# A change to a kernel

A Trainium2 kernel in Tile for eight cores. Each change is traced through the code before it is run; then its result is given, and at the end why.

## The inputs

From the reference program:

~~~python
D_MODEL = 1024
BATCH = 1
SEQ = 2048
DEPTH = 2
N_A_LAYERS = DEPTH // 2
N_B_LAYERS = DEPTH - N_A_LAYERS
CHUNK = 128
A_EXPAND = 2
A_WIDTH = A_EXPAND * D_MODEL
A_GROUPS = 16
A_GROUP_DIM = A_WIDTH // A_GROUPS
HEAD_DIM = 64
N_Q_HEADS = D_MODEL // HEAD_DIM
N_KV_HEADS = max(1, N_Q_HEADS // 8)
Q_PER_KV = N_Q_HEADS // N_KV_HEADS
B_WIDTH = N_Q_HEADS * HEAD_DIM
KV_WIDTH = N_KV_HEADS * HEAD_DIM
WINDOW = 128
ROPE_THETA = 10000.0
EPS = 1e-5
kernel_name = "yoco_gmlp_swa_sink_hybrid"
_drawn_inputs = setup_float32
def setup_float32(seed: int = 0) -> dict:
    key = jax.random.key(0)
    ks = jax.random.split(key, 20)
    f32 = jnp.float32
    nrm = lambda k, shp, sc: jax.random.normal(k, shp, f32) * sc
    return {
        "x": nrm(ks[0], (BATCH, SEQ, D_MODEL), 1.0),
        "a_norm_g": 1.0 + nrm(ks[1], (N_A_LAYERS, D_MODEL), 0.02),
        "a_w_in": nrm(ks[2], (N_A_LAYERS, D_MODEL, 3 * A_WIDTH), D_MODEL ** -0.5),
        "a_ln_g": 1.0 + nrm(ks[3], (N_A_LAYERS, A_WIDTH), 0.02),
        "a_ln_b": nrm(ks[4], (N_A_LAYERS, A_WIDTH), 0.02),
        "a_ws": nrm(ks[5], (N_A_LAYERS, A_GROUPS, CHUNK, CHUNK), 0.5 * CHUNK ** -0.5),
        "a_bs": 1.0 + nrm(ks[6], (N_A_LAYERS, A_GROUPS, CHUNK), 0.02),
        "a_w_out": nrm(ks[7], (N_A_LAYERS, A_WIDTH, D_MODEL), 0.5 * A_WIDTH ** -0.5),
        "kv_norm_g": 1.0 + nrm(ks[8], (D_MODEL,), 0.02),
        "w_kv": nrm(ks[9], (D_MODEL, 2 * KV_WIDTH), D_MODEL ** -0.5),
        "b_kv": nrm(ks[10], (2 * KV_WIDTH,), 0.02),
        "b_norm_g": 1.0 + nrm(ks[11], (N_B_LAYERS, D_MODEL), 0.02),
        "b_w_in": nrm(ks[12], (N_B_LAYERS, D_MODEL, 2 * B_WIDTH), D_MODEL ** -0.5),
        "b_bq": nrm(ks[13], (N_B_LAYERS, B_WIDTH), 0.02),
        "b_sinks": nrm(ks[14], (N_B_LAYERS, N_Q_HEADS), 1.0),
        "b_w_out": nrm(ks[15], (N_B_LAYERS, B_WIDTH, D_MODEL), B_WIDTH ** -0.5),
        "final_norm_g": 1.0 + nrm(ks[16], (D_MODEL,), 0.02),
    }
def setup_float32(seed=0):
    import zlib
    import numpy as np
    out = dict(_drawn_inputs(seed))
    spreads = {}
    factors = {'a_norm_g': 5.861,
     'a_ln_g': 8.0,
     'a_ln_b': 8.0,
     'a_bs': 8.0,
     'kv_norm_g': 8.0,
     'b_kv': 4.956,
     'b_norm_g': 8.0,
     'b_bq': 8.0,
     'b_sinks': 64.0,
     'final_norm_g': 8.179}
    for name, (base, spread) in spreads.items():
        noise = np.random.default_rng([zlib.crc32(name.encode()), seed]).standard_normal(out[name].shape)
        drawn = base * np.exp(spread * noise) if base else spread * noise
        out[name] = __import__('jax').numpy.asarray(drawn.astype(out[name].dtype))
    for name, factor in factors.items():
        out[name] = (out[name] * factor).astype(out[name].dtype)
    return out
def setup_inputs():
    return {k: jnp.asarray(v).astype(jnp.bfloat16) for k, v in setup_float32(0).items()}
~~~

## The kernel

This version passes the check below.

~~~python
import ml_dtypes
import numpy as np
from concourse import bass, mybir
from concourse.libnrt import PhysicalAddress, get_dma_mask_from_physical, logical_to_physical_core_id
BF = mybir.dt.bfloat16
F32 = mybir.dt.float32
ALU = mybir.AluOpType
ACT = mybir.ActivationFunctionType
AX = mybir.AxisListType
EPS = 1e-5
NEG = -1.0e30
def input_shard_spec():
    return {"x": (None, ("core_a", "core_b", "hbm"), None)}
def _tables():
    pos = np.arange(2048, dtype=np.float32)
    inv = (np.float32(10000.0) ** (-np.arange(0, 64, 2, dtype=np.float32) / np.float32(64))).astype(np.float32)
    ang = (pos[:, None] * inv[None, :]).astype(np.float32)
    cos, sin = np.cos(ang), np.sin(ang)
    t = np.concatenate([cos, cos, -sin, sin], axis=1).astype(np.float32)
    t = t.reshape(8, 2, 128, 128).transpose(0, 2, 1, 3).reshape(8, 128, 256)
    neg = np.zeros((8, 128, 1), np.float32)
    neg[0] = NEG / 64
    return np.ascontiguousarray(np.concatenate([t, neg], axis=2))
def _masks():
    p, f = np.arange(128)[:, None], np.arange(128)[None, :]
    mc, mp, ml = (f >= p), (f < p), (f <= p)
    m = np.concatenate([np.tile(mc, (1, 4)), np.tile(mp, (1, 4)), ml], axis=1)
    return np.ascontiguousarray(m.astype(ml_dtypes.bfloat16))
def kernel(tc, ins, outs):
    with tc.manual_schedule(engines={mybir.EngineType.PE, mybir.EngineType.Activation, mybir.EngineType.DVE}):
        _kernel(tc, ins, outs)
def _kernel(tc, ins, outs):
    nc = tc.nc
    out = outs[0]
    table = nc.inline_tensor(_tables(), name="rope_table")
    eye_t = nc.inline_tensor(np.eye(128, dtype=ml_dtypes.bfloat16), name="eye_table")
    mask_t = nc.inline_tensor(_masks(), name="mask_table")
    with tc.tile_pool(name="const", bufs=1) as cp, tc.tile_pool(name="work", bufs=2) as wk, \
            tc.tile_pool(name="wts", bufs=13) as wp, \
            tc.tile_pool(name="ps", bufs=1, space=bass.MemoryType.PSUM) as pp:
        def bank(i, shape, dt=F32):
            return pp.tile(shape, dt, tag=f"b{i}", name=f"ps{i}")
        ident = cp.tile([128, 128], BF, name="ident")
        nc.scalar.dma_start(ident[:], eye_t[:, :])
        gla = cp.tile([8, 128], BF, name="gla")
        x = cp.tile([128, 2, 1024], BF, name="x")
        nc.sync.dma_start(x[:, 0, :], ins["x"][0, 0:128, :])
        nc.sync.dma_start(gla[:], ins["a_norm_g"][0].rearrange("(k p) -> k p", p=128))
        nc.sync.dma_start(x[:, 1, :], ins["x"][0, 128:256, :])
        wv = ins["a_w_in"][0].rearrange("(k p) n -> p k n", p=128)
        def wload(view, k0, n0):
            t = wp.tile([128, 4, 512], BF, tag="w", name="w")
            nc.sync.dma_start(t[:], view[:, k0:k0 + 4, n0:n0 + 512])
            return t
        def wload_rows(view, f0):
            t = wp.tile([128, 2, 1024], BF, tag="w", name="wr")
            nc.sync.dma_start(t[:], view[:, f0:f0 + 2, :])
            return t
        Wv = []
        for nb in range(4):
            Wv.append([wload(wv, k0, 2048 + nb * 512) for k0 in (0, 4)])
            if nb == 1:
                ws = cp.tile([128, 16, 128], BF, name="ws", tag="T4a")
                nc.sync.dma_start(ws[:], ins["a_ws"][0].rearrange("g t s -> t g s"))
                bs_b = cp.tile([128, 2048], BF, name="bs_b", tag="T4c")
                nc.sync.dma_start(bs_b[:], ins["a_bs"][0].flatten().partition_broadcast(128))
        Wu, Wg = [], []
        for nb in range(4):
            Wg.append([wload(wv, k0, 4096 + nb * 512) for k0 in (0, 4)])
            Wu.append([wload(wv, k0, nb * 512) for k0 in (0, 4)])
        wov = ins["a_w_out"][0].rearrange("(k p) n -> p k n", p=128)
        Wo = [wload_rows(wov, f) for f in range(0, 16, 2)]
        wkv = cp.tile([128, 8, 256], BF, name="wkv")
        nc.sync.dma_start(wkv[:], ins["w_kv"][:].rearrange("(k p) n -> p k n", p=128))
        fg = cp.tile([128, 1024], BF, name="fg")
        nc.sync.dma_start(fg[:], ins["final_norm_g"][:].partition_broadcast(128))
        wbv = ins["b_w_in"][0].rearrange("(k p) n -> p k n", p=128)
        Wbq = [[wload(wbv, k0, nb * 512) for k0 in (0, 4)] for nb in range(2)]
        Wbg = [[wload(wbv, k0, 1024 + nb * 512) for k0 in (0, 4)] for nb in range(2)]
        wbo = ins["b_w_out"][0].rearrange("(k p) n -> p k n", p=128)
        Wbo = [wload_rows(wbo, f) for f in range(0, 8, 2)]
        masks = cp.tile([128, 1152], BF, name="masks")
        mc4 = masks[:, 0:512].rearrange("p (j f) -> p j f", j=4)
        mp4 = masks[:, 512:1024].rearrange("p (j f) -> p j f", j=4)
        mc = masks[:, 0:128]
        gl = cp.tile([48, 128], BF, name="gl")
        nc.gpsimd.dma_start(gl[16:32, :], ins["a_ln_g"][0].rearrange("(k p) -> k p", p=128))
        nc.gpsimd.dma_start(gl[32:48, :], ins["a_ln_b"][0].rearrange("(k p) -> k p", p=128))
        nc.gpsimd.dma_start(gl[0:8, :], ins["b_norm_g"][0].rearrange("(k p) -> k p", p=128))
        nc.gpsimd.dma_start(gl[8:16, :], ins["kv_norm_g"][:].rearrange("(k p) -> k p", p=128))
        nc.gpsimd.dma_start(masks[:], mask_t[:, :])
        bqr = cp.tile([1, 1024], BF, name="bqr")
        nc.gpsimd.dma_start(bqr[:], ins["b_bq"][:])
        bkvr = cp.tile([1, 256], BF, name="bkvr")
        nc.gpsimd.dma_start(bkvr[:], ins["b_kv"][:].rearrange("(o n) -> o n", o=1))
        sk = cp.tile([128, 16], BF, name="sk")
        nc.gpsimd.dma_start(sk[:], ins["b_sinks"][0].partition_broadcast(128))
        tab = cp.tile([128, 257], F32, name="tab")
        pid = nc.gpsimd.partition_id()
        nc.gpsimd.dma_start(tab[:], table[bass.ds(pid, 1), :, :].rearrange("o p n -> (o p) n"))
        mhalf = cp.tile([128, 1], F32, name="mhalf")
        nc.vector.memset(mhalf[:], -0.5)
        ones = cp.tile([128, 512], BF, name="ones")
        nc.vector.memset(ones[:], 1.0)
        ones_f = cp.tile([128, 128], F32, name="ones_f")
        nc.vector.memset(ones_f[:], 1.0)
        warm = bank(7, [128, 512])
        silu_table = cp.tile([128, 1], F32, name="silu_table")
        nc.scalar.activation(silu_table[:], mhalf[:], ACT.Silu)
        for _ in range(5):
            nc.tensor.matmul(warm[:], ones[:, 0:128], ones[:], start=True, stop=True)
        def pow_rs(dst, src, scale):
            t = wk.tile([128, 1], F32, tag="pw", name="pw")
            nc.vector.tensor_scalar(t[:], src, scale, EPS, ALU.mult, ALU.add)
            nc.gpsimd.tensor_tensor(dst, t[:], mhalf[:], ALU.pow)
        ga_ps = bank(6, [128, 8], BF)
        nc.tensor.transpose(ga_ps[:], gla[:], ident[0:8, 0:8])
        ag = cp.tile([128, 8], F32, name="ag")
        nc.vector.tensor_copy(ag[:], ga_ps[:])
        ident_f = cp.tile([128, 128], F32, name="ident_f")
        xT = cp.tile([128, 8, 256], BF, name="xT", tag="T4d")
        rx = cp.tile([128, 2], F32, name="rx")
        ssx = [wk.tile([128, 1], F32, tag="ss", name="ss") for c in range(2)]
        for c in range(2):
            junk = wk.tile([128, 1024], BF, tag="junk", name="junk", bufs=1)
            nc.scalar.activation(junk[:], x[:, c, :], ACT.Square, accum_out=ssx[c][:])
            for hh in range(2):
                tp = bank(c * 2 + hh, [128, 4, 128], BF)
                for k in range(4):
                    kk = hh * 4 + k
                    nc.tensor.transpose(tp[:, k, :], x[:, c, kk * 128:(kk + 1) * 128], ident[:])
                nc.vector.tensor_tensor(xT[:, hh * 4:hh * 4 + 4, c * 128:(c + 1) * 128], tp[:], ag[:, hh * 4:hh * 4 + 4].unsqueeze(2).to_broadcast([128, 4, 128]), ALU.mult)
        vraw_ = cp.tile([128, 2, 2048], F32, name="vraw", tag="T16")
        vraw = [vraw_[:, c, :] for c in range(2)]
        vst = [cp.tile([128, 4, 6], F32, name=f"vst{c}") for c in range(2)]
        vh_ = cp.tile([128, 2, 2048], BF, name="vh", tag="T8b")
        vh = [vh_[:, c, :] for c in range(2)]
        wsT = cp.tile([128, 16, 128], BF, name="wsT", tag="T4b")
        Cc = cp.tile([128, 16, 128], F32, name="Cc", tag="T8a")
        rx2 = cp.tile([128, 2], F32, name="rx2")
        rb = cp.tile([128, 256], F32, name="rb")
        gt = cp.tile([128, 48], F32, name="gt")
        gt32 = cp.tile([128, 16], F32, name="gt32")
        def vblock(nb):
            pss = [bank(4 + c if nb == 0 else nb * 2 % 4 + c, [128, 512]) for c in range(2)]
            for kh in ((0, 8),) if nb else ((0, 4), (4, 8)):
                for c in range(2):
                    for k in range(*kh):
                        nc.tensor.matmul(pss[c][:], xT[:, k, c * 128:(c + 1) * 128], Wv[nb][k // 4][:, k % 4, :], start=(k == 0), stop=(k == 7))
            for c in range(2):
                nc.scalar.copy(vraw[c][:, nb * 512:(nb + 1) * 512], pss[c][:])
                nc.vector.bn_stats(vst[c][:, nb, :], pss[c][:])
        vblock(0)
        for c in range(2):
            pow_rs(rx[:, c:c + 1], ssx[c][:], 1.0 / 1024)
        nc.vector.tensor_copy(ident_f[:], ident[:])
        nc.vector.tensor_tensor(rx2[:], rx[:], rx[:], ALU.mult)
        dgs = []
        for c in range(2):
            dg = wk.tile([128, 128], F32, tag="dg", name="dg")
            nc.vector.tensor_scalar(dg[:], ident_f[:], rx[:, c:c + 1], None, ALU.mult)
            dgs.append(dg)
        vblock(1)
        rb_ps = bank(7, [128, 256])
        for c in range(2):
            nc.tensor.matmul(rb_ps[:, c * 128:(c + 1) * 128], ones_f[:], dgs[c][:], start=True, stop=True)
        nc.scalar.copy(rb[:], rb_ps[:])
        gt_ps = bank(6, [128, 48], BF)
        nc.tensor.transpose(gt_ps[:], gl[:], ident[0:48, 0:48])
        nc.vector.tensor_copy(gt[:], gt_ps[:])
        lng, lnb = gt[:, 16:32], gt[:, 32:48]
        nc.vector.tensor_scalar(gt32[:], gt[:, 0:16], 32.0, None, ALU.mult)
        bg, kvg = gt32[:, 0:8], gt32[:, 8:16]
        for h in range(2):
            tp = bank(4 + h, [128, 8, 128], BF)
            for g in range(8):
                nc.tensor.transpose(tp[:, g, :], ws[:, h * 8 + g, :], ident[:])
            nc.vector.tensor_tensor(wsT[:, h * 8:h * 8 + 8, :], tp[:], mc.unsqueeze(1).to_broadcast([128, 8, 128]), ALU.mult)
        vblock(2)
        rss = {}
        for q in range(4):
            rss[q] = bank(4 + q, [128, 4, 128])
            nc.tensor.matmul(rss[q][:].rearrange("p a b -> p (a b)"), ones[:, 0:128], wsT[:, q * 4:q * 4 + 4, :].rearrange("p a b -> p (a b)"), start=True, stop=True)
        def make_cc(q):
            for g in range(4):
                gi = q * 4 + g
                nc.vector.scalar_tensor_tensor(Cc[:, gi, :], rss[q][:, g, :], lnb[:, gi:gi + 1], bs_b[:, gi * 128:(gi + 1) * 128], ALU.mult, ALU.add)
        for q in range(3):
            make_cc(q)
        vblock(3)
        mv = cp.tile([128, 2, 2], F32, name="mv")
        for c in range(2):
            nc.vector.bn_aggr(mv[:, c, :], vst[c][:].rearrange("p a b -> p (a b)"))
        sv_ = cp.tile([128, 2], F32, name="sv_")
        nc.vector.tensor_tensor(sv_[:], mv[:, :, 1], rx2[:], ALU.mult)
        nc.vector.tensor_scalar(sv_[:], sv_[:], EPS, None, ALU.add)
        rv = cp.tile([128, 2], F32, name="rv")
        nc.gpsimd.tensor_tensor(rv[:], sv_[:], mhalf[:].to_broadcast([128, 2]), ALU.pow)
        sc_ = cp.tile([128, 2], F32, name="sc_")
        nm = cp.tile([128, 1], F32, name="nm")
        def make_vh():
            nc.vector.tensor_tensor(sc_[:], rv[:], rx[:], ALU.mult)
            nc.vector.tensor_scalar(nm[:], mv[:, 1, 0:1], sc_[:, 1:2], -1.0, ALU.mult, ALU.mult)
            nc.vector.tensor_scalar(vh[0][:], vraw[0][:], mv[:, 0, 0:1], sc_[:, 0:1], ALU.subtract, ALU.mult)
            nc.scalar.activation(vh[1][:], vraw[1][:], ACT.Identity, bias=nm[:], scale=sc_[:, 1:2])
        yT = cp.tile([128, 16, 256], BF, name="yT", tag="T8c")
        uss = {}
        LAG = 3
        for i in range(16 + LAG):
            if i < 16:
                nb, co = i // 4, (i % 4) * 128
                ps_u, ps_g = bank(i % 2, [128, 256]), bank(2 + i % 2, [128, 256])
                for k in range(8):
                    nc.tensor.matmul(ps_g[:], Wg[nb][k // 4][:, k % 4, co:co + 128], xT[:, k, :], start=(k == 0), stop=(k == 7))
                for k in range(8):
                    nc.tensor.matmul(ps_u[:], Wu[nb][k // 4][:, k % 4, co:co + 128], xT[:, k, :], start=(k == 0), stop=(k == 7))
                gs = wk.tile([128, 256], F32, tag="gs", name="gs")
                nc.vector.tensor_tensor(gs[:], ps_g[:], rb[:], ALU.mult)
                sl = wk.tile([128, 256], F32, tag="sl", name="sl")
                nc.scalar.activation(sl[:], gs[:], ACT.Silu)
                us = wk.tile([128, 256], F32, tag="us", name="us", bufs=4)
                nc.vector.tensor_tensor(us[:], ps_u[:], sl[:], ALU.mult)
                uss[i] = us
                if i == 0:
                    make_vh()
                if i == 1:
                    make_cc(3)
            m = i - LAG
            if m >= 0:
                ps_s = bank(4 + (m + 2) % 4 if m < 14 else 4 + m % 2, [128, 256])
                for c in range(2):
                    nc.tensor.matmul(ps_s[:, c * 128:(c + 1) * 128], vh[c][:, m * 128:(m + 1) * 128], wsT[:, m, :], start=True, stop=True)
                s2 = wk.tile([128, 2, 128], F32, tag="s2", name="s2")
                nc.vector.scalar_tensor_tensor(s2[:], ps_s[:].rearrange("p (c t) -> p c t", c=2), lng[:, m:m + 1], Cc[:, m, :].unsqueeze(1).to_broadcast([128, 2, 128]), ALU.mult, ALU.add)
                s3 = wk.tile([128, 256], F32, tag="s3", name="s3", bufs=2)
                nc.gpsimd.tensor_tensor(s3[:], uss[m][:], rb[:], ALU.mult)
                nc.vector.tensor_tensor(yT[:, m, :], s2[:].rearrange("p c t -> p (c t)"), s3[:], ALU.mult)
        mli = cp.tile([128, 4, 128], mybir.dt.int32, name="mli")
        nc.vector.tensor_copy(mli[:], masks[:, 1024:1152].unsqueeze(1).to_broadcast([128, 4, 128]))
        skn = cp.tile([128, 16], F32, name="skn")
        for n in range(2):
            for hf in range(2):
                nc.vector.tensor_scalar(skn[:, n * 8 + hf * 4:n * 8 + hf * 4 + 4], sk[:, n * 8:n * 8 + 8].rearrange("p (j h) -> p h j", h=2)[:, hf, :], -1.0, None, ALU.mult)
        negr = cp.tile([128, 128], BF, name="negr")
        nc.vector.tensor_scalar(negr[:], ones[:, 0:128], tab[:, 256:257], None, ALU.mult)
        fg32 = cp.tile([128, 1024], F32, name="fg32", tag="T4e")
        nc.gpsimd.tensor_scalar(fg32[:], fg[:], 32.0, None, ALU.mult)
        hres = [cp.tile([128, 1024], F32, name=f"hres{c}") for c in range(2)]
        hsp = cp.tile([128, 4, 1024], BF, name="hsp", tag="T8b")
        hhi, hlo = [hsp[:, c, :] for c in range(2)], [hsp[:, 2 + c, :] for c in range(2)]
        hTk_ = cp.tile([128, 2, 8, 128], BF, name="hTk", tag="T4a")
        hTb_ = cp.tile([128, 2, 8, 128], BF, name="hTb", tag="T4b")
        hTk, hTb = [hTk_[:, c] for c in range(2)], [hTb_[:, c] for c in range(2)]
        def rnorm32(dst, pss, base, hr, after_first=None):
            s_ = [wk.tile([128, 1], F32, tag=f"ss{n}", name="ss") for n in range(2)]
            for n in range(2):
                sl_ = slice(n * 512, n * 512 + 512)
                nc.vector.tensor_tensor(hr[:, sl_], pss[n][:], base[:, sl_], ALU.add)
                junk = wk.tile([128, 512], BF, tag="junk2", name="junk2")
                nc.scalar.activation(junk[:], hr[:, sl_], ACT.Square, accum_out=s_[n][:])
                if n == 0 and after_first is not None:
                    after_first()
            t = wk.tile([128, 1], F32, tag="pw", name="pw")
            nc.vector.tensor_scalar(t[:], s_[0][:], s_[1][:], 1024 * EPS, ALU.add, ALU.add)
            nc.gpsimd.tensor_tensor(dst, t[:], mhalf[:], ALU.pow)
        def wa_mm(c, pss, f0, f1):
            for f in range(f0, f1):
                for n in range(2):
                    nc.tensor.matmul(pss[n][:], yT[:, f, c * 128:(c + 1) * 128], Wo[f // 2][:, f % 2, n * 512:(n + 1) * 512], start=(f == 0), stop=(f == 15))
        rhs_ = {}
        def hchain_a(c, pss):
            rhs_[c] = wk.tile([128, 1], F32, tag="rh", name="r")
            rnorm32(rhs_[c][:], pss, x[:, c, :], hres[c])
        def hchain_b(c):
            r = rhs_[c]
            for n in range(2):
                sl_ = slice(n * 512, n * 512 + 512)
                nc.scalar.activation(hhi[c][:, sl_], hres[c][:, sl_], ACT.Copy, scale=r[:])
                nc.vector.scalar_tensor_tensor(hlo[c][:, sl_], hres[c][:, sl_], r[:], hhi[c][:, sl_], ALU.mult, ALU.subtract)
        def transpose_h(c, k_first):
            for q in range(2):
                tp = bank(q, [128, 4, 128])
                for k in range(4):
                    kk = (q * 4 + k) * 128
                    nc.tensor.matmul(tp[:, k, :], hhi[c][:, kk:kk + 128], ident[:], start=True, stop=False)
                    nc.tensor.matmul(tp[:, k, :], hlo[c][:, kk:kk + 128], ident[:], start=False, stop=True)
                sl_ = slice(q * 4, q * 4 + 4)
                for which in ("kb" if k_first else "bk"):
                    if which == "b":
                        nc.vector.tensor_tensor(hTb[c][:, sl_, :], tp[:], bg[:, sl_].unsqueeze(2).to_broadcast([128, 4, 128]), ALU.mult)
                    else:
                        for k in range(4):
                            nc.scalar.activation(hTk[c][:, q * 4 + k, :], tp[:, k, :], ACT.Copy, scale=kvg[:, q * 4 + k:q * 4 + k + 1])
        kvb = [cp.tile([128, 384], BF, name=f"kvb{i}") for i in range(3)]
        def rope(dst_a, dst_b, ps, n, c):
            cosb = tab[:, c * 128:c * 128 + 64].unsqueeze(1).to_broadcast([128, n, 64])
            p3 = ps.rearrange("p (h d) -> p h d", d=64)
            b3 = dst_b.rearrange("p (h d) -> p h d", d=64)
            nc.vector.tensor_tensor(dst_a.rearrange("p (h d) -> p h d", d=64), p3, cosb, ALU.mult)
            for hf in range(2):
                s_ = tab[:, c * 128 + 64 + hf * 32:c * 128 + 96 + hf * 32].unsqueeze(1).to_broadcast([128, n, 32])
                nc.vector.tensor_tensor(b3[:, :, hf * 32:hf * 32 + 32], p3[:, :, (1 - hf) * 32:(2 - hf) * 32], s_, ALU.mult)
        krs = {}
        def kv_mm(c):
            ps = bank(2, [128, 256])
            for k in range(8):
                nc.tensor.matmul(ps[:], hTk[c][:, k, :], wkv[:, k, :], start=(k == 0), stop=False)
            nc.tensor.matmul(ps[:], ones[0:1, 0:128], bkvr[:], start=False, stop=True)
            nc.scalar.copy(kvb[1 + c][:, 256:384], ps[:, 128:256])
            krs[c] = ps
        def k_rope(c):
            ps = krs[c]
            ra = wk.tile([128, 128], F32, tag="ka", name="ra")
            rb_ = wk.tile([128, 128], F32, tag="kb", name="rb_")
            rope(ra[:], rb_[:], ps[:, 0:128], 2, c)
            kr = wk.tile([128, 2, 2, 64], BF, tag="kr", name="kr")
            for d in range(2):
                nc.vector.tensor_tensor(kr[:, :, d, :], ra[:].rearrange("p (h d) -> p h d", d=64), rb_[:].rearrange("p (h d) -> p h d", d=64), ALU.add)
            krs[c] = kr
        def k_tr(c):
            tp = bank(3, [128, 2, 128], BF)
            for h in range(2):
                nc.tensor.transpose(tp[:, h, :], krs[c][:, h, :, :].rearrange("p a b -> p (a b)"), ident[:])
            nc.scalar.copy(kvb[1 + c][:, 0:256], tp[:].rearrange("p a b -> p (a b)"))
        sg_ = cp.tile([128, 2, 1024], F32, name="sg", tag="T8a")
        sg = [sg_[:, c] for c in range(2)]
        def gate(c, n):
            ps = bank(6 + n, [128, 512])
            for k in range(8):
                nc.tensor.matmul(ps[:], hTb[c][:, k, :], Wbg[n][k // 4][:, k % 4, :], start=(k == 0), stop=(k == 7))
            nc.scalar.activation(sg[c][:, n * 512:(n + 1) * 512], ps[:], ACT.Silu)
        qT_ = cp.tile([128, 4, 4, 128], BF, name="qT", tag="T4c")
        qT = [[qT_[:, 2 * c + n] for n in range(2)] for c in range(2)]
        qrs = {}
        def q_mm(c, n):
            ps = bank(6 + n, [128, 512])
            for k in range(8):
                nc.tensor.matmul(ps[:], hTb[c][:, k, :], Wbq[n][k // 4][:, k % 4, :], start=(k == 0), stop=False)
            nc.tensor.matmul(ps[:], ones[0:1, 0:128], bqr[:, n * 512:(n + 1) * 512], start=False, stop=True)
            qrs[c, n] = ps
        def q_rope(c, n):
            ps = qrs[c, n]
            a = wk.tile([128, 512], F32, tag="qa", name="qa")
            b = wk.tile([128, 512], F32, tag="qb", name="qb")
            rope(a[:], b[:], ps[:], 8, c)
            qr = wk.tile([128, 512], BF, tag="qr", name="qr")
            nc.gpsimd.tensor_tensor(qr[:], a[:], b[:], ALU.add)
            qrs[c, n] = qr
        def q_tr(c, n, bk):
            tp = bank(bk, [128, 4, 128], BF)
            for j in range(4):
                nc.tensor.transpose(tp[:, j, :], qrs[c, n][:, j * 128:(j + 1) * 128], ident[:])
            nc.scalar.copy(qT[c][n][:], tp[:])
        yy = cp.tile([128, 4, 1024], BF, name="yy", tag="T8c")
        yB = [yy[:, c] for c in range(2)]
        units = [(c, n, hf) for c in (1, 0) for n in range(2) for hf in range(2)]
        st = {}
        def hs(t, n, hf):
            return t[:, n * 512:(n + 1) * 512].rearrange("p (j h d) -> p h j d", h=2, d=64)[:, hf, :, :]
        def scores(u):
            c, n, hf = units[u]
            prev, cur = kvb[c], kvb[c + 1]
            rows = slice(hf * 64, hf * 64 + 64)
            b0 = u % 2 * 2
            pps, cps = bank(b0, [128, 4, 128]), bank(b0 + 1, [128, 4, 128])
            for j in range(4):
                if c == 0:
                    nc.tensor.matmul(pps[:, j, :], ones[rows, 0:128], negr[rows, 0:128], start=True, stop=False)
                nc.tensor.matmul(pps[:, j, :], qT[c][n][rows, j, :], prev[rows, n * 128:(n + 1) * 128], start=(c != 0), stop=True)
            for j in range(4):
                nc.tensor.matmul(cps[:, j, :], qT[c][n][rows, j, :], cur[rows, n * 128:(n + 1) * 128], start=True, stop=True)
            st[u] = dict(pps=pps, cps=cps)
        def select(u):
            s = st[u]
            nc.vector.copy_predicated(s["pps"][:].rearrange("p a b -> p (a b)"), mli[:].rearrange("p a b -> p (a b)"), s["cps"][:].rearrange("p a b -> p (a b)"))
        def rowmax(u):
            s = st[u]
            s["mx"] = wk.tile([128, 4], F32, tag="mx", name="mx")
            nc.vector.reduce_max(s["mx"][:], s["pps"][:], AX.X)
        def negmax(u):
            c, n, hf = units[u]
            s = st[u]
            s0 = n * 8 + hf * 4
            nb = wk.tile([128, 4], F32, tag="nb", name="nb")
            nc.vector.scalar_tensor_tensor(nb[:], s["mx"][:], -0.125, skn[:, s0:s0 + 4], ALU.mult, ALU.min)
            es = wk.tile([128, 4], F32, tag="es", name="es")
            nc.gpsimd.tensor_tensor(es[:], nb[:], skn[:, s0:s0 + 4], ALU.subtract)
            s["nb"], s["es"] = nb, es
        def exps(u):
            c, n, hf = units[u]
            s = st[u]
            P = wk.tile([128, 4, 128], BF, tag="P", name="P")
            dn = wk.tile([128, 4], F32, tag="dn", name="dn")
            for j in range(4):
                nc.scalar.activation(P[:, j, :], s["pps"][:, j, :], ACT.Exp, bias=s["nb"][:, j:j + 1], scale=0.125, accum_out=dn[:, j:j + 1])
            nc.scalar.activation(s["es"][:], s["es"][:], ACT.Exp)
            den = wk.tile([128, 4], F32, tag="den", name="den")
            nc.gpsimd.tensor_tensor(den[:], dn[:], s["es"][:], ALU.add)
            s["P"], s["den"] = P, den
        def p_tr(u):
            c, n, hf = units[u]
            s = st[u]
            tp = bank(4, [128, 4, 128], BF)
            for j in range(4):
                nc.tensor.transpose(tp[:, j, :], s["P"][:, j, :], ident[:])
            pr = wk.tile([128, 4, 128], BF, tag="pr", name="pr")
            nc.scalar.copy(pr[:], tp[:])
            s["pr"] = pr
        def recip(u):
            c, n, hf = units[u]
            s = st[u]
            den = s["den"]
            nc.vector.reciprocal(den[:], den[:])
            sd = wk.tile([128, 4, 64], F32, tag="sd", name="sd")
            nc.gpsimd.tensor_tensor(sd[:], hs(sg[c], n, hf), den[:].unsqueeze(2).to_broadcast([128, 4, 64]), ALU.mult)
            s["sd"] = sd
        def pmask(u):
            s = st[u]
            pr = s["pr"]
            pTc = wk.tile([128, 4, 128], BF, tag="pTc", name="pTc")
            pTp = wk.tile([128, 4, 128], BF, tag="pTp", name="pTp")
            nc.vector.tensor_tensor(pTc[:], pr[:], mc4, ALU.mult)
            nc.vector.tensor_tensor(pTp[:], pr[:], mp4, ALU.mult)
            s["pTc"], s["pTp"] = pTc, pTp
        def pv(u):
            c, n, hf = units[u]
            s = st[u]
            vp = kvb[c][:, 256 + n * 64:256 + n * 64 + 64]
            vc = kvb[c + 1][:, 256 + n * 64:256 + n * 64 + 64]
            o = bank(5, [128, 4, 64])
            for j in range(4):
                nc.tensor.matmul(o[:, j, :], s["pTp"][:, j, :], vp, start=True, stop=False)
                nc.tensor.matmul(o[:, j, :], s["pTc"][:, j, :], vc, start=False, stop=True)
            s["o"] = o
        def y_out(u):
            c, n, hf = units[u]
            s = st[u]
            nc.vector.tensor_tensor(hs(yB[c], n, hf), s["o"][:], s["sd"][:], ALU.mult)
        yBT = [yy[:, 2 + c].rearrange("p (k r) -> p k r", k=8) for c in range(2)]
        fo_ = cp.tile([128, 2, 1024], BF, name="fo", tag="T4d")
        fo = [fo_[:, c] for c in range(2)]
        def y_tr(c, n):
            tp = bank(4, [128, 4, 128], BF)
            for k in range(4):
                kk = (n * 4 + k) * 128
                nc.tensor.transpose(tp[:, k, :], yB[c][:, kk:kk + 128], ident[:])
            nc.scalar.copy(yBT[c][:, n * 4:n * 4 + 4, :], tp[:])
        def wb_mm(c, n, ps, k0, k1):
            for k in range(k0, k1):
                nc.tensor.matmul(ps[:], yBT[c][:, k, :], Wbo[k // 2][:, k % 2, n * 512:(n + 1) * 512], start=(k == 0), stop=(k == 7))
        fin = {}
        def final_a(c, pss):
            h2 = wk.tile([128, 1024], F32, tag="h2", name="h2", bufs=1)
            r = wk.tile([128, 1], F32, tag="rh", name="r")
            h2g = wk.tile([128, 512], F32, tag="h2g", name="h2g", bufs=1)
            rnorm32(r[:], pss, hres[c], h2, lambda: nc.gpsimd.tensor_tensor(h2g[:], h2[:, 0:512], fg32[:, 0:512], ALU.mult))
            fin[c] = h2, r, h2g
        def final_b(c):
            h2, r, h2g = fin[c]
            nc.scalar.activation(fo[c][:, 0:512], h2g[:], ACT.Copy, scale=r[:])
            nc.vector.scalar_tensor_tensor(fo[c][:, 512:1024], h2[:, 512:1024], r[:], fg32[:, 512:1024], ALU.mult, ALU.mult)
        gath = [cp.tile([128, 8, 1024], BF, name=f"gath{c}", tag=["T16", "gath1"][c]) for c in range(2)]
        with tc.collective(replica_groups=[list(range(8))], shared_outs=[kvb[0][:], gath[0][:], gath[1][:]], sems=4) as cc:
            def send_halo():
                for arm in tc.SwitchCoreId([mybir.EngineType.Pool], n=512):
                    rank = arm.logical % 8
                    nxt = logical_to_physical_core_id(arm.logical - rank + (rank + 1) % 8, arm.node_id_4)
                    pa = PhysicalAddress.from_phys(nxt, node_id=arm.node_id_4)
                    mask = get_dma_mask_from_physical(arm.pa.phys, nxt)
                    cc.remote_dma(kvb[0][:], kvb[2][:], remote_sem=cc.sems[0], pid=pa.pnc, routing_id=pa.rid, dma_engine_mask=mask)
                    prv = logical_to_physical_core_id(arm.logical - rank + (rank + 7) % 8, arm.node_id_4)
                    cc.wait_inc(cc.sems[0], bin(get_dma_mask_from_physical(prv, arm.pa.phys)).count("1"), acquire=[kvb[0][:]])
            def store(c, parts):
                for arm in tc.SwitchCoreId([mybir.EngineType.Pool, mybir.EngineType.SP], n=512):
                    rank = arm.logical % 8
                    dstc = logical_to_physical_core_id(arm.logical - rank, arm.node_id_4)
                    if rank == 0:
                        nc.sync.dma_start(out[0, c * 128:(c + 1) * 128, :], fo[c][:])
                        tot = 0
                        for r in range(1, 8):
                            sp = logical_to_physical_core_id(arm.logical + r, arm.node_id_4)
                            tot += bin(get_dma_mask_from_physical(sp, dstc)).count("1")
                        dv = out[0].rearrange("(r c p) n -> c p r n", r=8, c=2)[c]
                        for s, n0, n1 in parts:
                            cc.wait_inc(cc.sems[s], tot, acquire=[gath[c][:, :, n0:n1]])
                            nc.sync.dma_start(dv[:, 1:8, n0:n1], gath[c][:, 1:8, n0:n1])
                    else:
                        pa = PhysicalAddress.from_phys(dstc, node_id=arm.node_id_4)
                        mask = get_dma_mask_from_physical(arm.pa.phys, dstc)
                        for s, n0, n1 in parts:
                            cc.remote_dma(gath[c][:, rank, n0:n1], fo[c][:, n0:n1], remote_sem=cc.sems[s], pid=pa.pnc, routing_id=pa.rid, dma_engine_mask=mask)
            def ps2(b0):
                return [bank(b0 + n, [128, 512]) for n in range(2)]
            p1 = ps2(6)
            wa_mm(1, p1, 0, 16)
            hchain_a(1, p1)
            hchain_b(1)
            p0 = ps2(4)
            wa_mm(0, p0, 0, 13)
            transpose_h(1, False)
            wa_mm(0, p0, 13, 16)
            hchain_a(0, p0)
            q_mm(1, 0)
            q_rope(1, 0)
            kv_mm(1)
            hchain_b(0)
            k_rope(1)
            q_mm(1, 1)
            q_rope(1, 1)
            k_tr(1)
            send_halo()
            q_tr(1, 0, 4)
            transpose_h(0, True)
            gate(1, 0)
            q_tr(1, 1, 5)
            kv_mm(0)
            k_rope(0)
            gate(1, 1)
            k_tr(0)
            gate(0, 0)
            scores(0)
            select(0)
            gate(0, 1)
            rowmax(0)
            negmax(0)
            wbp = {}
            def filler(t):
                if t == 1:
                    q_mm(0, 0)
                    q_rope(0, 0)
                elif t == 2:
                    q_mm(0, 1)
                    q_rope(0, 1)
                elif t == 3:
                    q_tr(0, 0, 4)
                elif t == 4:
                    q_tr(0, 1, 4)
                elif t == 6:
                    y_tr(1, 0)
                    y_tr(1, 1)
                    wbp[1] = ps2(6)
                    wb_mm(1, 0, wbp[1][0], 0, 8)
                elif t == 7:
                    wb_mm(1, 1, wbp[1][1], 0, 8)
                elif t == 8:
                    final_a(1, wbp[1])
                    y_tr(0, 0)
                    wbp[0] = ps2(6)
                    for n in range(2):
                        wb_mm(0, n, wbp[0][n], 0, 4)
                elif t == 9:
                    final_b(1)
            exps(0)
            for t in range(1, 11):
                if t < 8:
                    scores(t)
                    select(t)
                if 0 <= t - 3:
                    y_out(t - 3)
                if t < 8:
                    rowmax(t)
                if 0 <= t - 1 < 8:
                    recip(t - 1)
                if t < 8:
                    negmax(t)
                filler(t)
                if 0 <= t - 1 < 8:
                    p_tr(t - 1)
                if 0 <= t - 2 < 8:
                    pv(t - 2)
                if t < 8:
                    exps(t)
                if 0 <= t - 1 < 8:
                    pmask(t - 1)
                if t == 9:
                    store(1, [(1, 0, 1024)])
            y_tr(0, 1)
            for n in range(2):
                wb_mm(0, n, wbp[0][n], 4, 8)
            final_a(0, wbp[0])
            final_b(0)
            store(0, [(2, 0, 512), (3, 512, 1024)])
~~~

## The check

Each version is built for the chip and then run in the instruction-level simulator with its race detector on. The run must end, and the outputs must be finite and agree with the reference within bounds. A version can fail by a data race, a semaphore race, a deadlock, NaN or inf, wrong values, a read of memory that it has not written, or a refusal by the build. The simulator fills memory that was never written with NaN and refuses most reads of bytes that still belong to an earlier tile. Tile gives a tile its slot at its first write; tiles of one tag take their slots in the order in which the code first writes them, while other ready work may be reordered; a deadlock over slots is found when the kernel is built. The race detector takes semaphore waits and drains, with what follows from them, as order. Queue order serves between TensorE's matmuls and transposes, except in the row-tile case below; on another engine it does not order a compute instruction's write after an earlier compute instruction's read, whatever the distance. It also counts as data races, when nothing orders them, two engines on one PSUM bank and 32-partition quadrant, reads included; two matmuls from different row tiles of one tiling mode into one bank and quadrant; and two Pool instructions in which different Q7 cores both read or both write the same 16 partitions, the cores being counted from each operand's start partition. A wait on an engine's compute instruction covers its earlier compute instructions. Most reads of SBUF or PSUM bytes last written under another tensor's name are refused, padding included.

## Change 1, to the kernel above

~~~diff
--- before.py
+++ after.py
@@ -24,7 +24,7 @@
 def _masks():
     p, f = np.arange(128)[:, None], np.arange(128)[None, :]
     mc, mp, ml = (f >= p), (f < p), (f <= p)
-    m = np.concatenate([np.tile(mc, (1, 4)), np.tile(mp, (1, 4)), ml], axis=1)
+    m = np.concatenate([mc, mp, ml], axis=1)
     return np.ascontiguousarray(m.astype(ml_dtypes.bfloat16))
 def kernel(tc, ins, outs):
     with tc.manual_schedule(engines={mybir.EngineType.PE, mybir.EngineType.Activation, mybir.EngineType.DVE}):
@@ -61,9 +61,7 @@
             Wv.append([wload(wv, k0, 2048 + nb * 512) for k0 in (0, 4)])
             if nb == 1:
                 ws = cp.tile([128, 16, 128], BF, name="ws", tag="T4a")
-                nc.sync.dma_start(ws[:], ins["a_ws"][0].rearrange("g t s -> t g s"))
-                bs_b = cp.tile([128, 2048], BF, name="bs_b", tag="T4c")
-                nc.sync.dma_start(bs_b[:], ins["a_bs"][0].flatten().partition_broadcast(128))
+                nc.sync.dma_start(ws[:].rearrange("p a s -> p (a s)"), ins["a_ws"][0].rearrange("g (a b) s -> (g a) (b s)", a=8))
         Wu, Wg = [], []
         for nb in range(4):
             Wg.append([wload(wv, k0, 4096 + nb * 512) for k0 in (0, 4)])
@@ -79,9 +77,9 @@
         Wbg = [[wload(wbv, k0, 1024 + nb * 512) for k0 in (0, 4)] for nb in range(2)]
         wbo = ins["b_w_out"][0].rearrange("(k p) n -> p k n", p=128)
         Wbo = [wload_rows(wbo, f) for f in range(0, 8, 2)]
-        masks = cp.tile([128, 1152], BF, name="masks")
-        mc4 = masks[:, 0:512].rearrange("p (j f) -> p j f", j=4)
-        mp4 = masks[:, 512:1024].rearrange("p (j f) -> p j f", j=4)
+        masks = cp.tile([128, 384], BF, name="masks")
+        mc4 = masks[:, 0:128].unsqueeze(1).to_broadcast([128, 4, 128])
+        mp4 = masks[:, 128:256].unsqueeze(1).to_broadcast([128, 4, 128])
         mc = masks[:, 0:128]
         gl = cp.tile([48, 128], BF, name="gl")
         nc.gpsimd.dma_start(gl[16:32, :], ins["a_ln_g"][0].rearrange("(k p) -> k p", p=128))
@@ -89,6 +87,9 @@
         nc.gpsimd.dma_start(gl[0:8, :], ins["b_norm_g"][0].rearrange("(k p) -> k p", p=128))
         nc.gpsimd.dma_start(gl[8:16, :], ins["kv_norm_g"][:].rearrange("(k p) -> k p", p=128))
         nc.gpsimd.dma_start(masks[:], mask_t[:, :])
+        early = cp.tile([128, 2, 2048], BF, name="early", tag="gath1")
+        bsr, bsb = early[0:1, 0, :], early[:, 1, :].rearrange("p (g t) -> p g t", g=16)
+        nc.gpsimd.dma_start(bsr, ins["a_bs"][0].rearrange("(o g) t -> o (g t)", o=1))
         bqr = cp.tile([1, 1024], BF, name="bqr")
         nc.gpsimd.dma_start(bqr[:], ins["b_bq"][:])
         bkvr = cp.tile([1, 256], BF, name="bkvr")
@@ -173,21 +174,30 @@
         bg, kvg = gt32[:, 0:8], gt32[:, 8:16]
         for h in range(2):
             tp = bank(4 + h, [128, 8, 128], BF)
-            for g in range(8):
-                nc.tensor.transpose(tp[:, g, :], ws[:, h * 8 + g, :], ident[:])
-            nc.vector.tensor_tensor(wsT[:, h * 8:h * 8 + 8, :], tp[:], mc.unsqueeze(1).to_broadcast([128, 8, 128]), ALU.mult)
+            for r in range(8):
+                nc.tensor.transpose(tp[:, r, :], ws[:, h * 8 + r, :], ident[:])
+            nc.vector.tensor_tensor(
+                wsT[:].rearrange("p g (a b) -> p b g a", b=16)[:, h * 8:h * 8 + 8],
+                tp[:].rearrange("p b (g a) -> p b g a", a=8),
+                mc.rearrange("p (a b) -> p b a", b=16)[:, h * 8:h * 8 + 8, :].unsqueeze(2).to_broadcast([128, 8, 16, 8]), ALU.mult)
         vblock(2)
         rss = {}
-        for q in range(4):
-            rss[q] = bank(4 + q, [128, 4, 128])
-            nc.tensor.matmul(rss[q][:].rearrange("p a b -> p (a b)"), ones[:, 0:128], wsT[:, q * 4:q * 4 + 4, :].rearrange("p a b -> p (a b)"), start=True, stop=True)
+        def cc_mm(q):
+            rs, bb = bank(4 + q % 2 * 2, [128, 4, 128]), bank(5 + q % 2 * 2, [128, 4, 128])
+            nc.tensor.matmul(rs[:].rearrange("p a b -> p (a b)"), ones[:, 0:128], wsT[:, q * 4:q * 4 + 4, :].rearrange("p a b -> p (a b)"), start=True, stop=True)
+            nc.tensor.matmul(bb[:].rearrange("p a b -> p (a b)"), ones[0:1, 0:128], bsr[:, q * 512:(q + 1) * 512], start=True, stop=True)
+            nc.scalar.copy(bsb[:, q * 4:q * 4 + 4, :], bb[:])
+            rss[q] = rs
         def make_cc(q):
             for g in range(4):
                 gi = q * 4 + g
-                nc.vector.scalar_tensor_tensor(Cc[:, gi, :], rss[q][:, g, :], lnb[:, gi:gi + 1], bs_b[:, gi * 128:(gi + 1) * 128], ALU.mult, ALU.add)
-        for q in range(3):
+                nc.vector.scalar_tensor_tensor(Cc[:, gi, :], rss[q][:, g, :], lnb[:, gi:gi + 1], bsb[:, gi, :], ALU.mult, ALU.add)
+        for q in range(2):
+            cc_mm(q)
             make_cc(q)
         vblock(3)
+        for q in range(2, 4):
+            cc_mm(q)
         mv = cp.tile([128, 2, 2], F32, name="mv")
         for c in range(2):
             nc.vector.bn_aggr(mv[:, c, :], vst[c][:].rearrange("p a b -> p (a b)"))
@@ -223,11 +233,11 @@
                 uss[i] = us
                 if i == 0:
                     make_vh()
-                if i == 1:
-                    make_cc(3)
+                if i in (1, 2):
+                    make_cc(i + 1)
             m = i - LAG
             if m >= 0:
-                ps_s = bank(4 + (m + 2) % 4 if m < 14 else 4 + m % 2, [128, 256])
+                ps_s = bank(4 + m % 4, [128, 256])
                 for c in range(2):
                     nc.tensor.matmul(ps_s[:, c * 128:(c + 1) * 128], vh[c][:, m * 128:(m + 1) * 128], wsT[:, m, :], start=True, stop=True)
                 s2 = wk.tile([128, 2, 128], F32, tag="s2", name="s2")
@@ -236,7 +246,7 @@
                 nc.gpsimd.tensor_tensor(s3[:], uss[m][:], rb[:], ALU.mult)
                 nc.vector.tensor_tensor(yT[:, m, :], s2[:].rearrange("p c t -> p (c t)"), s3[:], ALU.mult)
         mli = cp.tile([128, 4, 128], mybir.dt.int32, name="mli")
-        nc.vector.tensor_copy(mli[:], masks[:, 1024:1152].unsqueeze(1).to_broadcast([128, 4, 128]))
+        nc.vector.tensor_copy(mli[:], masks[:, 256:384].unsqueeze(1).to_broadcast([128, 4, 128]))
         skn = cp.tile([128, 16], F32, name="skn")
         for n in range(2):
             for hf in range(2):
@@ -332,12 +342,15 @@
         qT_ = cp.tile([128, 4, 4, 128], BF, name="qT", tag="T4c")
         qT = [[qT_[:, 2 * c + n] for n in range(2)] for c in range(2)]
         qrs = {}
+        def q_parts(c, n):
+            ps = bank(6 + n, [128, 512])
+            qrs[c, n] = ps
+            for k in range(8):
+                yield nc.tensor.matmul(ps[:], hTb[c][:, k, :], Wbq[n][k // 4][:, k % 4, :], start=(k == 0), stop=False)
+            yield nc.tensor.matmul(ps[:], ones[0:1, 0:128], bqr[:, n * 512:(n + 1) * 512], start=False, stop=True)
         def q_mm(c, n):
-            ps = bank(6 + n, [128, 512])
-            for k in range(8):
-                nc.tensor.matmul(ps[:], hTb[c][:, k, :], Wbq[n][k // 4][:, k % 4, :], start=(k == 0), stop=False)
-            nc.tensor.matmul(ps[:], ones[0:1, 0:128], bqr[:, n * 512:(n + 1) * 512], start=False, stop=True)
-            qrs[c, n] = ps
+            for _ in q_parts(c, n):
+                pass
         def q_rope(c, n):
             ps = qrs[c, n]
             a = wk.tile([128, 512], F32, tag="qa", name="qa")
@@ -439,15 +452,18 @@
         yBT = [yy[:, 2 + c].rearrange("p (k r) -> p k r", k=8) for c in range(2)]
         fo_ = cp.tile([128, 2, 1024], BF, name="fo", tag="T4d")
         fo = [fo_[:, c] for c in range(2)]
-        def y_tr(c, n):
-            tp = bank(4, [128, 4, 128], BF)
-            for k in range(4):
-                kk = (n * 4 + k) * 128
+        def y_tr(c, ns, bk):
+            tp = bank(bk, [128, 4 * len(ns), 128], BF)
+            for k in range(4 * len(ns)):
+                kk = (ns[0] * 4 + k) * 128
                 nc.tensor.transpose(tp[:, k, :], yB[c][:, kk:kk + 128], ident[:])
-            nc.scalar.copy(yBT[c][:, n * 4:n * 4 + 4, :], tp[:])
-        def wb_mm(c, n, ps, k0, k1):
+            nc.scalar.copy(yBT[c][:, ns[0] * 4:ns[0] * 4 + 4 * len(ns), :], tp[:])
+        def wb_parts(c, n, ps, k0, k1):
             for k in range(k0, k1):
-                nc.tensor.matmul(ps[:], yBT[c][:, k, :], Wbo[k // 2][:, k % 2, n * 512:(n + 1) * 512], start=(k == 0), stop=(k == 7))
+                yield nc.tensor.matmul(ps[:], yBT[c][:, k, :], Wbo[k // 2][:, k % 2, n * 512:(n + 1) * 512], start=(k == 0), stop=(k == 7))
+        def wb_mm(*args):
+            for _ in wb_parts(*args):
+                pass
         fin = {}
         def final_a(c, pss):
             h2 = wk.tile([128, 1024], F32, tag="h2", name="h2", bufs=1)
@@ -491,7 +507,7 @@
                             cc.remote_dma(gath[c][:, rank, n0:n1], fo[c][:, n0:n1], remote_sem=cc.sems[s], pid=pa.pnc, routing_id=pa.rid, dma_engine_mask=mask)
             def ps2(b0):
                 return [bank(b0 + n, [128, 512]) for n in range(2)]
-            p1 = ps2(6)
+            p1 = [bank(0, [128, 512]), bank(2, [128, 512])]
             wa_mm(1, p1, 0, 16)
             hchain_a(1, p1)
             hchain_b(1)
@@ -506,77 +522,77 @@
             hchain_b(0)
             k_rope(1)
             q_mm(1, 1)
-            q_rope(1, 1)
+            q_tr(1, 0, 4)
+            transpose_h(0, True)
             k_tr(1)
             send_halo()
-            q_tr(1, 0, 4)
-            transpose_h(0, True)
+            q_rope(1, 1)
             gate(1, 0)
             q_tr(1, 1, 5)
             kv_mm(0)
             k_rope(0)
             gate(1, 1)
+            gate(0, 0)
             k_tr(0)
-            gate(0, 0)
+            gate(0, 1)
             scores(0)
-            select(0)
-            gate(0, 1)
-            rowmax(0)
-            negmax(0)
             wbp = {}
-            def filler(t):
-                if t == 1:
-                    q_mm(0, 0)
+            queue = [q_parts(0, 0), q_parts(0, 1)]
+            def fill(count):
+                for _ in range(count):
+                    while queue:
+                        try:
+                            next(queue[0])
+                            break
+                        except StopIteration:
+                            queue.pop(0)
+            for t in range(8):
+                select(t)
+                if t == 2:
                     q_rope(0, 0)
-                elif t == 2:
-                    q_mm(0, 1)
+                if t == 3:
                     q_rope(0, 1)
-                elif t == 3:
-                    q_tr(0, 0, 4)
-                elif t == 4:
-                    q_tr(0, 1, 4)
-                elif t == 6:
-                    y_tr(1, 0)
-                    y_tr(1, 1)
-                    wbp[1] = ps2(6)
-                    wb_mm(1, 0, wbp[1][0], 0, 8)
-                elif t == 7:
-                    wb_mm(1, 1, wbp[1][1], 0, 8)
-                elif t == 8:
-                    final_a(1, wbp[1])
-                    y_tr(0, 0)
-                    wbp[0] = ps2(6)
-                    for n in range(2):
-                        wb_mm(0, n, wbp[0][n], 0, 4)
-                elif t == 9:
-                    final_b(1)
-            exps(0)
-            for t in range(1, 11):
-                if t < 8:
-                    scores(t)
-                    select(t)
-                if 0 <= t - 3:
-                    y_out(t - 3)
-                if t < 8:
-                    rowmax(t)
-                if 0 <= t - 1 < 8:
+                    q_tr(0, 0, 6)
+                if t == 4:
+                    q_tr(0, 1, 7)
+                if t == 6:
+                    y_tr(1, (0, 1), 6)
+                    wbp[1] = [bank(7, [128, 512]), bank(6, [128, 512])]
+                    queue += [wb_parts(1, n, wbp[1][n], 0, 8) for n in range(2)]
+                if t:
+                    fill(3)
+                if t < 7:
+                    scores(t + 1)
+                if t >= 2:
+                    y_out(t - 2)
+                rowmax(t)
+                if t:
                     recip(t - 1)
-                if t < 8:
-                    negmax(t)
-                filler(t)
-                if 0 <= t - 1 < 8:
+                negmax(t)
+                if t:
                     p_tr(t - 1)
-                if 0 <= t - 2 < 8:
-                    pv(t - 2)
-                if t < 8:
-                    exps(t)
-                if 0 <= t - 1 < 8:
+                exps(t)
+                fill(4 if t else 9)
+                if t:
                     pmask(t - 1)
-                if t == 9:
-                    store(1, [(1, 0, 1024)])
-            y_tr(0, 1)
+                    pv(t - 1)
+            y_out(6)
+            recip(7)
+            p_tr(7)
+            fill(99)
+            pmask(7)
+            y_tr(0, (0,), 6)
+            wbp[0] = [bank(0, [128, 512]), bank(1, [128, 512])]
+            pv(7)
+            for n in range(2):
+                wb_mm(0, n, wbp[0][n], 0, 4)
+            y_out(7)
+            final_a(1, wbp[1])
+            y_tr(0, (1,), 4)
+            final_b(1)
             for n in range(2):
                 wb_mm(0, n, wbp[0][n], 4, 8)
+            store(1, [(1, 0, 1024)])
             final_a(0, wbp[0])
             final_b(0)
             store(0, [(2, 0, 512), (3, 512, 1024)])
~~~

### Trace

1. Hunks in order.
- `_masks`: the table goes from 1152 to 384 columns (mc, mp, ml).
- `ws`: loaded by a new DMA view. `bs_b` (tag T4c) is gone.
- `masks` is [128, 384]. mc4 and mp4 become broadcasts.
- `early` (tag gath1) holds `bsr` (row 0) and `bsb`, and a Pool DMA fills `bsr`.
- `wsT`: the eviction uses permuted views, from banks 4 and 5.
- `cc_mm`: banks 4/5 for even q and 6/7 for odd q, with a PE broadcast of the bias and a ScalarE copy to `bsb`.
- `make_cc(2)` and `make_cc(3)` run at i=1 and i=2. `ps_s` uses bank 4+m%4.
- `mli` reads columns 256:384.
- `q_parts` and `wb_parts` are generators. `y_tr` takes a list `ns` and a bank.
- `p1` uses banks 0 and 2.
- The pre-loop, the attention loop and the tail are re-ordered: `wbp[1]` is banks 7 and 6, `y_tr(0, (0,), 6)`, and `wbp[0]` is banks 0 and 1.

2. `ws`. Source `"g (a b) s -> (g a) (b s)"` with a=8 gives b=16, so partition g*8+a holds the rows t=a*16+b. `ws[:, h * 8 + r, :]` is b=h*8+r, and its transpose is [s, (g a)]. The output view puts it at `wsT[s, g, a*16+b]`. All three operands have shape [128, 8, 16, 8], and the mask is mc[s, a*16+b]. The values match the former layout, one input is in PSUM, and each operand keeps three free dims. The widths agree, so this closes.

3. Masks. Columns 0:128 are mc, 128:256 are mp and 256:384 are ml; the slices of mc4, mp4 and mli agree. Each is written by the one Pool DMA to `masks`.

4. `early`. It takes 8 KiB in a slot sized for gath[1] at 16 KiB, so the slot does not grow. `bsr` covers 16*128 = 2048 elements on partition 0, and the matmul reads `bsr[:, q*512:(q+1)*512]` with K=1 against `ones[0:1, 0:128]`. `bsb` rows q*4..q*4+3 are written by `nc.scalar.copy(bsb...)` before `make_cc(q)` reads them. The last use is `make_cc(3)` at i=2, long before gath[1] is used. How a peer's remote write waits for this slot lies inside `tc.collective`; the printed lines do not show it.

5. `cc_mm` banks. q=0 takes 4/5 after the wsT evictions; q=1 takes 6/7 after the `gt_ps` and `rb_ps` readers. After vblock(3), q=2 takes 4/5, whose readers (the copy and `make_cc(0)`) were emitted earlier, and q=3 likewise. vblock(2) and vblock(3) use banks 0..3. For m=0 at i=3, bank 4 needs `make_cc(2)`, emitted at i=1; m=2 needs bank 6, freed by `make_cc(3)` at i=2. Readers always precede the next writer.

6. Pre-loop. `p1` on banks 0 and 2 is read by `hchain_a(1, p1)` before `transpose_h(1)` takes bank 0 and `kv_mm(1)` takes bank 2. `q_mm(1, 1)` writes bank 7, and `q_rope(1, 1)` now comes later, but before `gate(1, 1)` reuses bank 7. `q_tr(1, 0, 4)` follows the p0 reads in `hchain_a(0, p0)`. None of these places a bank's reader behind something that needs the bank.

7. Loop, first trips. At t=0, fill(9) emits all nine parts of q(0,0) into bank 6. At t=1, fill(3) and fill(4) emit seven parts of q(0,1) in bank 7. At t=2, `q_rope(0, 0)` runs and fill(3) emits the last two parts. At t=3, `q_rope(0, 1)` runs and `q_tr(0, 0, 6)` takes bank 6 after its reader; scores(4) then uses qT[0][0], already written. At t=4, `q_tr(0, 1, 7)` precedes scores(6), issued at t=5. scores(t+1) takes the pair last read by exps(t-1), emitted one trip earlier. pv(t-1) on bank 5 follows y_out(t-2). This order is realizable.

8. Loop, last trips. At t=6, `y_tr(1, (0, 1), 6)` uses [128, 8, 128] bf16, which is 2048 bytes and one bank, and reads yB[1], completed by y_out(3) at t=5. Then `wbp[1] = [bank(7, ...), bank(6, ...)]`. There are sixteen matmuls: seven at t=6, seven at t=7 and two in `fill(99)`. The ninth is the first write of the bank 6 tile, after the ScalarE copy of y_tr. That is fine. So after `fill(99)`, bank 6 holds `wbp[1][1]`, whose only reader is `rnorm32` inside `final_a(1, wbp[1])`.

9. Tail. PE order, by the code: `fill(99)`, `y_tr(0, (0,), 6)`, `pv(7)`, `wb_mm(0, n, ..., 0, 4)`. DVE order: `pmask(7)`, `y_out(7)`, then `final_a(1, wbp[1])`. Question: is bank 6 free when y_tr writes it? Pool `ps` has bufs=1, and `bank(6)` is tag "b6", so the new tile needs the slot of `wbp[1][1]`. That slot is released only when all its accessors are done, including `nc.vector.tensor_tensor(hr[:, sl_], pss[n][:], base[:, sl_], ALU.add)` with n=1.

10. Following the wait. That add stands on DVE behind `y_out(7)`, which reads `s["o"]` written by `pv(7)`. `pv(7)` stands on PE behind the transposes of `y_tr(0, (0,), 6)`. Those transposes wait for the add. The cycle is: y_tr on bank 6 -> final_a(1) add -> y_out(7) -> pv(7) -> y_tr. `tc.manual_schedule(engines={PE, Activation, DVE})` fixes both engine orders, so neither pv(7) nor the add can move ahead. TensorE completes MATMULs in program order by the Trainium skill's TensorE page (Matmul & The Clock Gate), and its early weight pull does not let pv(7) pass a blocked transpose.

11. Could another slot save it? "b6" has one slot, and tiles of a tag are first written in code order, so y_tr cannot go before `wbp[1][1]` either. `wbp[1][0]` is in bank 7 and is not involved. The rank does not matter: these lines lie outside the SwitchCoreId arms. The cycle closes.

12. The rest of the tail. `wbp[0]` on banks 0/1 follows exps(6). `y_tr(0, (1,), 4)` follows the p_tr(7) copy. `store(1)` follows `final_b(1)`. No other cycle appears there.

13. Weighing. The slot cycle on bank 6 is certain on every schedule that keeps the pinned engine orders, and it is met when the kernel is built, before any value or race can be observed. The gath1 reuse in step 4 is only an unseen mechanism and would come later. The forecast is a deadlock over the slot of tag b6.

Verdict before the run: it deadlocks (chance of passing: 4 in 100).

### Result

The version deadlocked.

~~~text
concourse.bass_interp.DeadlockException: Deadlock detected!
Tile ps6_2801 (needed by I-2802, InstMatmult from kernel.py::459) is waiting for a slot of tag 'b6' of pool 'ps' (bufs=1); all of that tag's slots are held by ps6_2676.
If the tiles on a line above must be live at the same time, raise bufs= for their tag or give some of them another tag.
Core 0, ins I-2803, InstMatmult from kernel.py::459 deadlocked waiting for instruction I-2802, InstMatmult from kernel.py::459 to start in instruction I-2803
Core 0, ins I-2804, InstMatmult from kernel.py::459 deadlocked waiting for instruction I-2802, InstMatmult from kernel.py::459 to start in instruction I-2804
Core 0, ins I-2806, InstTensorCopy from kernel.py::460 deadlocked waiting for instruction I-2803, InstMatmult from kernel.py::459 to complete in instruction I-2806
Core 0, ins I-2806, InstTensorCopy from kernel.py::460 deadlocked waiting for instruction I-2805, InstMatmult from kernel.py::459 to complete in instruction I-2806
Core 0, ins I-2806, InstTensorCopy from kernel.py::460 deadlocked waiting for instruction I-2804, InstMatmult 
~~~

## Trying a fix

Steps 9 to 11 found it: ps6_2801, needed by transpose I-2802, is the tile of `y_tr(0, (0,), 6)`; ps6_2676 is `wbp[1][1]`, holding `b6`. I-2803, I-2804 and copy I-2806 queue behind. The repair needs a bank free before `pv(7)`: bank 3, last read by `select(7)`.

~~~diff
--- before.py
+++ after.py
@@ -582,5 +582,5 @@
             fill(99)
             pmask(7)
-            y_tr(0, (0,), 6)
+            y_tr(0, (0,), 3)
             wbp[0] = [bank(0, [128, 512]), bank(1, [128, 512])]
             pv(7)
~~~

Bank 3 last holds `cps` of `scores(7)`, whose only reader `select(7)` stands far earlier on DVE, so the transposes, `pv(7)`, `y_out(7)` and the add of `final_a(1)` can follow in turn. `wbp[0]` keeps banks 0 and 1, and the tile still fills half a bank. What remains is a second fault that the deadlock hid, above all in the reuse of `gath1` or the permuted `wsT` views; neither shows a flaw by the code. Chance of passing: 86 in 100.

The patched version passed the check.

The run confirms that no slot deadlock is left and that the `gath1` reuse and the permuted `wsT` views pass the check; the patched version was not run on a chip. Moving the tile to bank 3 cures the fault for the check. It gives up no part of the change and adds no order, since `select(7)` is long past. By the code, bank 2 would also serve, after `exps(7)`.

## Why change 1 failed

A tile of a one-slot tag can be written only when every accessor of the tile before it can finish without work queued behind that write. This follows from bufs=1 in pool `ps`, the engine orders kept by `manual_schedule`, and the message. Before the change `y_tr` always used bank 4, and `final_a(1, wbp[1])` stood before `wbp[0] = ps2(6)` took its banks.

On a chip. The build stops while the instructions are being ordered, so no program exists and nothing reaches a chip.

The trace in hindsight. Steps 9 and 10 decided it, by following the only reader of `wbp[1][1]` back to PE, and both hold. Recounted: nine q(0,0) matmuls at t=0; sixteen `wb_parts(1, ...)` matmuls as 7 + 7 + 2, the ninth being the first into bank 6; `early` 8 KiB against 16 KiB for gath[1]; `y_tr(1, (0, 1), 6)` one bank of 2048 bytes.

Step 4 left open how a peer's remote write waits for the `gath1` slot. The printed lines do not show it; the patched version keeps that reuse and passed. Step 10 rests on `manual_schedule` keeping engine order, whose definition is not printed; the message agrees. The pass also bears out step 12's finding of no other cycle.

To carry over. When a re-ordering gives a single-slot PSUM bank to a new tile, take each accessor of the tile already there and follow what it waits for, through its engine's earlier instructions and through the data that it and they read: none of it may need the new tile's first write or work queued behind it.
